# A change to a kernel

A Trainium2 kernel in raw Bass. Each change is traced through the code before it is run; then its result is given, and at the end why.

## The inputs

From the reference program:

~~~python
D_MODEL = 1024
BATCH = 1
SEQ = 512
DEPTH = 2
HEAD_DIM = 64
N_HEADS = D_MODEL // HEAD_DIM
BRANCH_WIDTH = N_HEADS * HEAD_DIM
N_MIXERS = 2
DILATED_PAIRS = ((128, 1), (512, 4), (2048, 16))
N_DIL_GROUPS = len(DILATED_PAIRS)
T5_BUCKETS = 32
T5_MAX_DISTANCE = 1024
GRID_W = 64
NA_ROWS = 8
NA_COLS = 16
NA_COL_BLOCK = 16
NA_SLAB = NA_COL_BLOCK + NA_COLS
RMS_EPS = 1e-6
NEG_INF = -1e30
N_A_LAYERS = (DEPTH + N_MIXERS - 1) // N_MIXERS
N_B_LAYERS = DEPTH // N_MIXERS
A_IN_COLS = N_DIL_GROUPS * 3 * BRANCH_WIDTH + BRANCH_WIDTH
B_IN_COLS = 4 * BRANCH_WIDTH
DEPTH_2 = 1
RWKV_HEADS = 8
RWKV_HEAD_DIM = 64
RWKV_WIDTH = RWKV_HEADS * RWKV_HEAD_DIM
DECAY_LORA = 64
ICLR_LORA = 64
GN_EPS = 64e-5
ATT_HEADS = 8
ATT_HEAD_DIM = 64
ATT_WIDTH = ATT_HEADS * ATT_HEAD_DIM
KV_LATENT = 128
IDX_HEADS = 8
IDX_HEAD_DIM = 64
TOPK_MAX = 256
Q_BLOCK = 128
NUM_BUCKETS = 32
MAX_DISTANCE = 128
NORM_EPS = 1e-6
N_SHIFT = 3 * RWKV_WIDTH + DECAY_LORA + ICLR_LORA
def setup_inputs(seed=0):
    out = dict(first_inputs(seed))
    for name, value in second_inputs(seed + 1).items():
        if name != "x":
            out[name + "_2"] = value
    return out
def setup_inputs(seed=0):
    import zlib
    import numpy as np
    out = dict(_drawn_inputs(seed))
    spreads = {}
    factors = {'norm_gain': 8.0,
     'a_q_gain': 8.0,
     'a_k_gain': 8.0,
     't5_bias': 8.0,
     'b_q_gain': 8.0,
     'b_k_gain': 8.0,
     'b_rpb': 7.016,
     'ada_b_2': 5.012,
     'norm_g_2': 4.584,
     'w2_2': 7.31,
     'a0_2': 2.811,
     'k_k_2': 49.984,
     'k_a_2': 4.95,
     'lnx_g_2': 64.0,
     'lnx_b_2': 200.0,
     'kv_norm_g_2': 24.944,
     'w_uk_2': 3.067,
     'rel_bias_2': 42.914,
     'w0_2': 3.783}
    for name, (base, spread) in spreads.items():
        noise = np.random.default_rng([zlib.crc32(name.encode()), seed]).standard_normal(out[name].shape)
        drawn = base * np.exp(spread * noise) if base else spread * noise
        out[name] = __import__('jax').numpy.asarray(drawn.astype(out[name].dtype))
    for name, factor in factors.items():
        out[name] = (out[name] * factor).astype(out[name].dtype)
    return out
~~~

## The kernel

This version passes the check below. Parts that the changes do not touch are left out, as marked.

~~~python
from contextlib import ExitStack
import numpy as np
import concourse.bass as bass
from concourse import mybir
F32 = mybir.dt.float32
F32R = mybir.dt.float32r
ALU = mybir.AluOpType
ACT = mybir.ActivationFunctionType
P = 128
SEQ = 512
D = 1024
KT = D // P
HEADS = 16
HD = 64
# ... lines 15 to 19 left out
NEG = -1e30
HUGE = 3e38
# ... lines 22 to 31 left out
C_REL = 640
CH = 64
LINE = 16
# ... lines 35 to 65 left out
        at = 0
# ... lines 67 to 71 left out
        half, exact = T5_BUCKETS // 2, T5_BUCKETS // 4
# ... lines 73 to 107 left out
    T.held = []
    nc.all_engine_barrier()
def col(tile, k):
    return tile[:, k:k + 1]
def stage_in(nc, T, I):
    with ExitStack() as ctx:
        sb = lambda n, s: ctx.enter_context(nc.sbuf_tensor(n, s, F32))
        sem = lambda n: T.sem(n)
# ... lines 116 to 135 left out
        at = {8 * REL: REL}
# ... lines 137 to 230 left out
def split_product(nc, out, lh, ll, rh, rl, first, last):
    nc.tensor.matmul(out, lh, rl, start=first, stop=False)
    nc.tensor.matmul(out, ll, rh, start=False, stop=False)
    return nc.tensor.matmul(out, lh, rh, start=False, stop=last)
def attention_layer(nc, T, I, L):
# ... lines 236 to 239 left out
    NR = NQK + (2 if L.turn_v else 1)
    VB = 0 if L.turn_v else G
    RING = L.ring
    RAW = L.raw
    SLOTS = 8
    EARLY = 2
    ROWS = 4
    STEPS = PAIRS * ROWS
    VW = G * P
    name = L.name
    w_in = I[L.w_in][0].rearrange("(k p) n -> p k n", p=P)
    w_out = I[L.w_out][0].rearrange("(k p) n -> p k n", p=P)
    X, Y, HH, HL = L.x, L.y, T.HH, T.HL
# ... lines 253 to 289 left out
    with ExitStack() as ctx:
        sb = lambda n, s: ctx.enter_context(nc.sbuf_tensor(f"{name}_{n}", s, F32))
        pb = lambda n, s: ctx.enter_context(nc.psum_tensor(f"{name}_{n}", s, F32))
        rb = lambda n, s: ctx.enter_context(nc.sbuf_tensor(f"{name}_{n}", s, F32R))
        sem = lambda n: T.sem(f"{name}_{n}")
        raw = sb("w_raw", [P, RAW, KT, P])
        wh, wl = rb("w_high", [P, RING + VB, KT, P]), rb("w_low", [P, RING + VB, KT, P])
        qk = sb("qk", [P, 2, NQK, SEQ])
        vt = sb("v", [P, 2, 4, VW])
# ... lines 299 to 302 left out
        rn = sb("rn", [P, SEQ])
        bias = sb("bias", [P, BH, L.bias_cols])
        logits = sb("logits", [P, 2, max(L.max_cols, SEQ)])
        probs = sb("probs", [P, 2, L.max_cols])
        pt = sb("pt", [P, 2, L.max_cols // P, P])
        gains = sb("gains", [P, NQK])
        ngain = T.norm_gain[:, L.index, :]
        peak = sb("peak", [P, 4])
        total = sb("total", [P, 2])
        inv = sb("inv", [P, 2])
# ... lines 313 to 328 left out
        ps_s = pb("scores", [P, L.score_banks, 512])
        ps_pt = pb("turned", [P, 2, 512])
        ps_ss = pb("ss", [P, 512])
        s_small = sem("gains_in")
        s_w = [sem(f"w{i}") for i in range(RAW)]
        s_wh, s_wl = sem("w_high"), sem("w_low")
# ... lines 335 to 337 left out
        s_bm = sem("bias_masked")
        s_nsq, s_nss, s_nln, s_nr, s_ht, s_h = sem("nsq"), sem("nss"), sem("nln"), sem("nr"), sem("ht"), sem("h")
        s_g, s_acc = sem("gains_ready"), sem("squares_added")
        s_proj, s_pf = sem("projected"), sem("proj_free")
# ... lines 342 to 345 left out
        s_S, s_l1, s_l2 = sem("scores_ready"), sem("peak_a"), sem("logits_ready")
        s_exp = sem("probs_ready")
        s_Ta, s_Tb, s_pa, s_pbk = sem("turned_a"), sem("turned_b"), sem("pt_a"), sem("pt_b")
        s_O, s_rc, s_pn = sem("o_ready"), sem("inv_ready"), sem("probs_normal")
        s_y = sem("y_kept")
# ... lines 351 to 355 left out
            def load(n):
                sp.dma_start(raw[:, n % RAW, :, :], block_src(order[n])).then_inc(s_w[n % RAW], 16)
# ... lines 358 to 543 left out
            def split_high(b):
                n = place[b]
                act.wait_ge(s_w[n % RAW], 16 * (n // RAW + 1))
                wait_slot_free(act, b)
                nc.scalar.activation(wh[:, slot_of(b), :, :], raw[:, n % RAW, :, :], ACT.Copy).then_inc(s_wh, 1)
# ... lines 549 to 586 left out
            def exps(t, h):
                A, p, r = 2 * t + h, t // ROWS, t % ROWS
                n = P * len(L.chunks[r])
                act.wait_ge(s_l2, A + 1)
                if t and L.masked:
                    act.wait_ge(s_pn, A - 1)
                elif t:
                    act.wait_ge(s_Tb, A - 1)
                into = raw_probs if L.masked else probs
                nc.scalar.activation(into[:, h, 0:n], logits[:, h, 0:n], ACT.Exp, scale=-1.0,
                                     bias=col(peak, 2 * h + 1), accum_out=col(total, h)).then_inc(s_exp, 1)
                if r == ROWS - 1 and 2 * p + h + BH < HEADS:
                    load_bias(2 * p + h + BH)
# ... lines 600 to 611 left out
            def keep_pt(t, h):
                A = 2 * t + h
                n = L.act_chunks(h, len(L.chunks[t % ROWS]))
                if n == 0:
                    return
                bank, c0 = L.turn_at(h, 0)
                act.wait_ge(s_Ta, t + 1 if L.bank_per_head else A + 1)
                if t:
                    act.wait_ge(s_O, t)
                nc.scalar.activation(pt[:, h, 0:n, :], ps_pt[:, bank, c0:c0 + n * P].rearrange("p (c n) -> p c n", n=P),
                                     ACT.Copy).then_inc(s_pa, 1)
# ... lines 623 to 696 left out
            def mask(head):
                pool.wait_ge(s_bias[head % BH], 16 * (head // BH + 1))
                if head >= BH:
                    q, h = divmod(head - BH, 2)
                    pool.wait_ge(s_l2, SLOTS * q + SLOTS - 1 + h)
                for c0, w, r0, m0 in L.mask_plan:
                    nc.gpsimd.tensor_tensor(bias[:, head % BH, c0:c0 + w], raw_bias[:, head % BH, r0:r0 + w],
                                            T.band[:, m0:m0 + w], ALU.add).then_inc(s_bm, 1)
# ... lines 705 to 796 left out
            def invert(t, h):
                A = 2 * t + h
                dve.wait_ge(s_exp, A + 1)
                if t and L.masked:
                    dve.wait_ge(s_pn, A - 1)
                nc.vector.reciprocal(col(inv, h), col(total, h)).then_inc(s_rc, 1)
# ... lines 803 to 808 left out
            def keep_pt(t, h):
                A = 2 * t + h
                n = len(L.chunks[t % ROWS])
                n0 = L.act_chunks(h, n)
                if n0 == n:
                    return
                bank, c0 = L.turn_at(h, n0)
                dve.wait_ge(s_Tb, t + 1 if L.bank_per_head else A + 1)
                if t:
                    dve.wait_ge(s_O, t)
                nc.vector.tensor_copy(pt[:, h, n0:n, :],
                                      ps_pt[:, bank, c0:c0 + (n - n0) * P].rearrange("p (c n) -> p c n", n=P)).then_inc(s_pbk, 1)
            def keep_y(t):
                p, r = divmod(t, ROWS)
                bank, c0 = L.o_at(t)
                dve.wait_ge(s_O, t + 1)
                nc.vector.tensor_tensor(Y[:, p, r * P:(r + 1) * P][:, ::-1], ps_pt[:, bank, c0:c0 + P],
                                        gate[:, p % 2, r * P:(r + 1) * P][:, ::-1], ALU.mult).then_inc(s_y, 1)
# ... lines 827 to 901 left out
    L.name, L.index, L.groups = "a", 0, 3
    L.w_in, L.w_out = "a_w_in", "a_w_out"
# ... lines 904 to 912 left out
    L.at = [0, 0, 1, 2, 3, 3, 4, 5, 6, 6, 7]
    L.masked = False
# ... lines 915 to 933 left out
    L.name, L.index, L.groups = "b", 1, 1
    L.w_in, L.w_out = "b_w_in", "b_w_out"
# ... lines 936 to 942 left out
    L.at = [0, 2, 4, 6, 7]
    L.masked = True
# ... lines 945 to 963 left out
class Ring:
    def __init__(self, nc, T, name, tile, blocks):
        self.slots, self.tile, self.blocks = tile.shape[1], tile, blocks
        self.sems = [T.sem(f"{name}_w{i}") for i in range(self.slots)]
        count, self.value = [0] * self.slots, []
# ... lines 969 to 971 left out
    def load(self, eng, n):
        for dst, src in self.blocks[n]:
            eng.dma_start(dst(self.tile[:, n % self.slots]), src).then_inc(self.sems[n % self.slots], 16)
    def wait(self, eng, n):
        eng.wait_ge(self.sems[n % self.slots], self.value[n])
    def at(self, n):
# ... lines 978 to 980 left out
C_COLS = dict(pr=0, pk=512, pv=1024, wdad=1536, za=1664, q=2176, ckv=2688, zb=2816, qi=3328, ki=3840, wi=3904,
              ga=3912, gb=4936)
C_SHIFTED = 13
# ... lines 984 to 989 stand in the diff
        sb = lambda n, s: ctx.enter_context(nc.sbuf_tensor(f"m_{n}", s, F32))
        pb = lambda n, s: ctx.enter_context(nc.psum_tensor(f"m_{n}", s, F32))
        sem = lambda n: T.sem(f"m_{n}")
        rb = lambda n, s: ctx.enter_context(nc.sbuf_tensor(f"m_{n}", s, F32R))
        SPLIT = 3
        wt = sb("wt", [P, 6, KT, P])
        wh, wl = rb("w_high", [P, SPLIT, KT, P]), rb("w_low", [P, SPLIT, KT, P])
        wwi, wit = sb("wwi", [P, KT, 8]), sb("wit", [8, SEQ])
        wwh, wwl = rb("wwi_high", [P, KT, 8]), rb("wwi_low", [P, KT, 8])
        ht = sb("ht", [P, 2, SEQ])
        ng = T.norm_gain[:, 2, :]
        scl = sb("scl", [P, KT])
# ... lines 1002 to 1010 stand in the diff
        s_proj, s_take = sem("projected"), sem("taken")
        s_hf, s_hh, s_wh, s_wl, s_wi = sem("h_full"), sem("h_high"), sem("w_high"), sem("w_low"), sem("wwi_split")
        s_lsq, s_lss, s_lr = sem("lat_sq"), sem("lat_ss"), sem("lat_r")
        w_in = I["w_in_2"][0].rearrange("(k p) n -> p k n", p=P)
        blocks = []
        plan = []
        for kind in ("ckv", "ki", "qi"):
            n = 4 if kind == "qi" else 1
            for j in range(n):
                plan.append((kind, TILE0[kind] + j))
                c0 = C_COLS[kind] + j * P
                if kind == "ki":
                    blocks.append([(lambda w: w[:, :, 0:HD], w_in[:, :, c0:c0 + HD]),
                                   (lambda w: w[:, :, HD:P], w_in[:, :, c0:c0 + HD])])
                else:
# ... lines 1026 to 1031 stand in the diff
            for n in range(min(ring.slots, len(blocks))):
                ring.load(sp, n)
            with nc.allow_non_contiguous_dma(reason="per-feature vectors, once"):
                sp.dma_start(latg[:, :], I["kv_norm_g_2"][0].rearrange("(d o) -> d o", o=1)).then_inc(s_latg, 16)
                sp.dma_start(wwi[:, :, :], w_in[:, :, C_COLS["wi"]:C_COLS["wi"] + 8]).then_inc(s_wwi, 16)
# ... lines 1037 to 1045 stand in the diff
                for k in range(KT):
                    if u == 0:
                        pe.wait_ge(s_h, k + 1)
                    mm = split_product(nc, ps[:, u % 2, :], wh[:, u % SPLIT, k, :], wl[:, u % SPLIT, k, :], HH[:, k, :],
                                       HL[:, k, :], k == 0, k == KT - 1)
                mm.then_inc(s_proj, 1)
# ... lines 1052 to 1067 stand in the diff
            def split_high(u):
                ring.wait(act, u)
                if u >= SPLIT:
                    act.wait_ge(s_proj, u - SPLIT + 1)
                nc.scalar.activation(wh[:, u % SPLIT, :, :], ring.at(u), ACT.Copy).then_inc(s_wh, 1)
# ... lines 1073 to 1108 left out
        def _(dve):
# ... lines 1110 to 1120 left out
                if k:
                    h_low(k - 1)
            h_low(KT - 1)
# ... lines 1124 to 1129 stand in the diff
                    nc.vector.scalar_tensor_tensor(out=out, in0=src, scalar=latg[:, 0:1], in1=rn[:, :], op0=ALU.mult,
                                                   op1=ALU.mult).then_inc(s_take, 1)
                elif kind == "qi":
                    dve.wait_ge(s_proj, u + 1)
                    nc.vector.tensor_copy(v(out)[:, :, ::-1], v(src)).then_inc(s_take, 1)
# ... lines 1135 to 1228 stand in the diff
                nonlocal stepped
                for _ in range(issue[pos]):
                    if stepped == NU * KT:
                        return
                    u, k = divmod(stepped, KT)
                    if k == 0:
                        pe.wait_ge(s_wl, u + 1)
                        if u >= 2:
                            pe.wait_ge(s_pt_k, u - 1)
                    mm = split_product(nc, ps_p[:, u % 2, :], wh[:, u % SPLIT, k, :], wl[:, u % SPLIT, k, :],
                                       T.HH[:, k, :], T.HL[:, k, :], k == 0, k == KT - 1)
# ... lines 1240 to 1299 stand in the diff
                    act.wait_ge(s_proj, u - SPLIT + 1)
                nc.scalar.activation(wh[:, u % SPLIT, :, :], wraw[:, u % RAW, :, :], ACT.Copy).then_inc(s_wh, 1)
            def take(u):
                kind, tile, _ = plan[u]
                src = ps_p[:, u % 2, :]
                act.wait_ge(s_proj, u + 1)
# ... lines 1306 to 1308 left out
                else:
                    n = u - 4
                    if n == 0:
                        act.wait_ge(s_onemu, 1)
# ... lines 1313 to 1315 left out
                    nc.scalar.activation(now[:, n % 2, :], src, ACT.Copy, scale=col(one_mu, tile))
                    nc.scalar.activation(before[:, n % 2, 1:SEQ], src[:, 0:SEQ - 1], ACT.Copy,
# ... lines 1318 to 1352 stand in the diff
            def split_low(u):
                pool.wait_ge(s_wh, u + 1)
                nc.gpsimd.tensor_tensor(wl[:, u % SPLIT, :, :], wraw[:, u % RAW, :, :], wh[:, u % SPLIT, :, :],
                                        ALU.subtract).then_inc(s_wl, 1)
            def after(pos):
                for u in done_at[pos]:
                    if u + SPLIT < NU:
                        split_low(u + SPLIT)
                    if u >= 4:
                        n = u - 4
# ... lines 1363 to 1460 stand in the diff
    NP = 4
    HB = 2
    C0 = float(np.exp(-0.5))
    PR, PK, PV, WA = TILE0["pr"], TILE0["pk"], TILE0["pv"], TILE0["wdad"]
    STEPS = [("mt", "v"), ("nt", "v"), ("pq", "v"), ("at", "s"), ("bt", "s"), ("kt", "s"), ("vt", "s"), ("m0", "v")]
# ... lines 1466 to 1470 left out
    per = {e: sum(HB for _, x in STEPS if x == e) for e in "vs"}
    where = {name: i for i, (name, _) in enumerate(STEPS)}
    BANKS = 4
    with ExitStack() as ctx:
        sb = lambda n, s: ctx.enter_context(nc.sbuf_tensor(f"r_{n}", s, F32))
        pb = lambda n, s: ctx.enter_context(nc.psum_tensor(f"r_{n}", s, F32))
        sem = lambda n: T.sem(f"r_{n}")
        bd = {n: sb("bd_" + n, [P, NCH, P]) for n in ("a", "b", "k", "bh", "kh", "v")}
        mt, nt, X, XT, Z, vt = (sb(n, [P, NCH, P]) for n in ("mt", "nt", "x", "xt", "z", "vt"))
        qt = sb("qt", [P, NCH, CH])
        xat, gg, bt, kc = (sb(n, [P, 2, NCH, P]) for n in ("xat", "gg", "bt", "kc"))
        ptm = sb("pt", [P, 2, NCH, CH])
# ... lines 1483 to 1491 left out
        part = lambda n: masks[:, CONST_COLS[n][0]:CONST_COLS[n][0] + CONST_COLS[n][1]]
        T.before, T.upto, T.pairs = part("before"), part("upto"), part("pairs")
        T.levels = part("levels").rearrange("p (n t) -> p n t", t=P)
        ps_m = [pb(f"m{n}", [P, 4, P]) for n in range(BANKS)]
        ps_u, ps_h, ps_y, ps_e = pb("u", [P, 512]), pb("h", [P, 512]), pb("y", [P, 512]), pb("e", [P, 512])
# ... lines 1497 to 1500 left out
        s_take = {"v": sem("taken_v"), "s": sem("taken_s")}
# ... lines 1502 to 1944 left out
def merge(nc, T, I, out):
    X, HH, HL, Y = T.X0, T.HH, T.HL, T.Y
    BANKS = 6
    SPLIT = 3
    with ExitStack() as ctx:
        sb = lambda n, s: ctx.enter_context(nc.sbuf_tensor(f"f_{n}", s, F32))
        pb = lambda n, s: ctx.enter_context(nc.psum_tensor(f"f_{n}", s, F32))
        sem = lambda n: T.sem(f"f_{n}")
        rb = lambda n, s: ctx.enter_context(nc.sbuf_tensor(f"f_{n}", s, F32R))
# ... lines 1954 to 1959 left out
        part = sb("part", [P, 2, SEQ])
        msum = sb("msum", [P, 2, SEQ])
        sq, rn = sb("sq", [P, 2, SEQ]), sb("rn", [P, SEQ])
        fg = sb("fg", [P, KT])
        otok = Y[:, :, :].rearrange("p (r h) n -> p r (h n)", r=4)
        ps = [pb(f"p{n}", [P, 512]) for n in range(BANKS)]
        ps_ss = pb("ss", [P, 512])
        s_small = sem("small")
        s_proj, s_exp, s_step, s_take = sem("projected"), sem("exp"), sem("step"), sem("taken")
        s_y, s_m = sem("gated"), sem("merged")
        s_wh, s_wl, s_yh, s_yl, s_mh, s_ml = (
            sem(n) for n in ("w_high", "w_low", "y_high", "y_low", "merged_high", "merged_low"))
        s_acc = sem("squares_added")
        s_sq, s_ss, s_ln, s_r, s_o, s_turn, s_tok = (
            sem(n) for n in ("sq", "ss", "ln", "r", "o", "turned", "token_major"))
        s_out = T.stored
        w_in = I["w_in_2"][0].rearrange("(k p) n -> p k n", p=P)
# ... lines 1977 to 1979 left out
        blocks, plan = [], []
# ... lines 1981 to 2038 left out
            def split_high(b):
                ring.wait(act, b)
                if b >= SPLIT:
                    act.wait_ge(s_proj, last_use[b - SPLIT] + 1)
                nc.scalar.activation(wh[:, b % SPLIT, :, :], ring.at(b), ACT.Copy).then_inc(s_wh, 1)
# ... lines 2044 to 2155 left out
def build(nc, I, out):
    I["scr_a"] = nc.dram_tensor("scr_a", [HEADS, A_ROWS * REL], F32, kind="Internal").ap()
    I["scr_b"] = nc.dram_tensor("scr_b", [HEADS, 8, B_Y, 8], F32, kind="Internal").ap()
    I["scr_c"] = nc.dram_tensor("scr_c", [8, C_REL], F32, kind="Internal").ap()
    with ExitStack() as ctx:
        sb = lambda n, s: ctx.enter_context(nc.sbuf_tensor(n, s, F32))
        T = Space()
        T.held = []
        def sem(name):
            T.held.append(nc.alloc_semaphore(name=name))
# ... lines 2166 to 2171 stand in the diff
        T.X0, T.Y = sb("X0", [P, KT, SEQ]), sb("Y", [P, KT, SEQ])
        T.HH, T.HL = (ctx.enter_context(nc.sbuf_tensor(n, [P, KT, SEQ], F32R)) for n in ("h_high", "h_low"))
        T.pair_ones_r = ctx.enter_context(nc.sbuf_tensor("pair_ones_r", [P, P], F32R))[:, :]
        T.eps = sb("eps", [P, LINE])
        T.norm_gain = sb("norm_gain", [P, 4, KT])
        T.rn = sb("rn", [P, SEQ])
        T.mod_lines = sb("mod", [P, 2 * LINE])
        T.mod, T.wi = T.mod_lines[:, 0:MODS], sb("wi", [P, 2 * LINE])
        T.causal = part("causal")
# ... lines 2181 to 2183 left out
        retire(nc, T)
        attention_layer(nc, T, I, layer_b(T, I))
# ... lines 2186 to 2192 stand in the diff
                sparse_attention(nc, T, I)
                retire(nc, T)
# ... lines 2195 to 2203 left out
    arrays, I = {}, {}
# ... lines 2205 to 2207 left out
        I[name] = nc.dram_tensor(f"in_{name}_dram", a.shape, _mybir.dt.from_np(a.dtype), kind="ExternalInput").ap()
# ... lines 2209 to 2212 left out
~~~

## The check

Each version is built for the chip and then run in the instruction-level simulator with its race detector on. The run must end, and the outputs must be finite and agree with the reference within bounds. A version can fail by a data race, a semaphore race, a deadlock, NaN or inf, wrong values, a read of memory that it has not written, or a refusal by the build. The simulator fills memory that was never written with NaN and refuses most reads of bytes that still belong to an earlier tile.

## Change 1, to the kernel above

~~~diff
--- before.py
+++ after.py
@@ -984,6 +984,9 @@
 TILE0 = dict(pr=0, pk=4, pv=8, wdad=12, q=13, ckv=17, qi=18, ki=22)
 C_TILES = 23
 GN_EPS = 64e-5
+S_RAW = 3
+S_PLAN = [(kind, TILE0[kind] + j, C_COLS[kind] + j * P) for kind in ("q", "pr", "pk", "pv", "wdad")
+          for j in range(1 if kind == "wdad" else 4)]
 def modulated_projections(nc, T, I):
     X, HH, HL = T.X0, T.HH, T.HL
     with ExitStack() as ctx:
@@ -1002,9 +1005,10 @@
         sq = sb("sq", [P, 1, SEQ])
         rn = sb("rn", [P, SEQ])
         latg = sb("latg", [P, 1])
-        ps_mod = pb("mod", [P, 512])
+        ps_mod, ps_wi = pb("mod", [P, 512]), pb("wi", [P, 512])
         ps = pb("proj", [P, 2, 512])
         ps_ss = pb("ss", [P, 512])
+        s_wip, s_wit = sem("wi_product"), sem("wi_kept")
         s_latg, s_wwi = sem("latent_gain"), sem("wwi")
         s_mod, s_modk = sem("mod"), sem("mod_kept")
         s_nln, s_ht, s_h = sem("lat_ln"), sem("ht"), sem("h")
@@ -1026,6 +1030,7 @@
                     blocks.append([(whole, w_in[:, :, c0:c0 + P])])
         ring = Ring(nc, T, "m", wt, blocks)
         NU = len(plan)
+        WI_AT = 3
         block = ctx.enter_context(nc.Block())
         @block.sync
         def _(sp):
@@ -1037,9 +1042,29 @@
             for n in range(ring.slots, len(blocks)):
                 sp.wait_ge(s_wl, n - ring.slots + 1)
                 ring.load(sp, n)
+            sp.dma_start(T.wuk[:, :], I["w_uk_2"][0].rearrange("c h d -> c (h d)")).then_inc(T.s_kvw, 16)
+            sp.dma_start(T.wuv[:, :], I["w_uv_2"][0].rearrange("c h d -> c (h d)")).then_inc(T.s_kvw, 16)
+            for u in range(S_RAW):
+                c0 = S_PLAN[u][2]
+                sp.dma_start(T.wraw[:, u, :, :], w_in[:, :, c0:c0 + P]).then_inc(T.s_wr[u], 16)
+            for h in range(8):
+                sp.dma_start(T.table[:, h, :], bass.AP(tensor=I["scr_c"].tensor, offset=h * C_REL,
+                                                       ap=[[1, P], [1, 512]])).then_inc(T.s_tab, 16)
         @block.tensor
         def _(pe):
             for u in range(NU):
+                if u == WI_AT:
+                    pe.wait_ge(s_wi, 2)
+                    for k in range(KT):
+                        mm = split_product(nc, ps_wi[0:8, :], wwh[:, k, :], wwl[:, k, :], HH[:, k, :], HL[:, k, :], k == 0,
+                                           k == KT - 1)
+                    mm.then_inc(s_wip, 1)
+                if u == WI_AT + 1:
+                    pe.wait_ge(s_wit, 1)
+                    for i in range(4):
+                        mm = nc.tensor.transpose(ps_mod[:, 32 + 8 * i:40 + 8 * i], wit[:, i * P:(i + 1) * P],
+                                                 T.ident[0:8, 0:8])
+                    mm.then_inc(s_mod, 1)
                 pe.wait_ge(s_wl, u + 1)
                 if u >= 2:
                     pe.wait_ge(s_take, u - 1)
@@ -1052,16 +1077,6 @@
                 if plan[u][0] == "ckv":
                     pe.wait_ge(s_lsq, 1)
                     nc.tensor.matmul(ps_ss[:, :], T.ones, sq[:, 0, :], start=True, stop=True).then_inc(s_lss, 1)
-            pe.wait_ge(s_take, NU - 1)
-            pe.wait_ge(s_wi, 2)
-            for k in range(KT):
-                mm = split_product(nc, ps[0:8, NU % 2, :], wwh[:, k, :], wwl[:, k, :], HH[:, k, :], HL[:, k, :], k == 0,
-                                   k == KT - 1)
-            mm.then_inc(s_proj, 1)
-            pe.wait_ge(s_take, NU + 1)
-            for i in range(4):
-                mm = nc.tensor.transpose(ps_mod[:, 32 + 8 * i:40 + 8 * i], wit[:, i * P:(i + 1) * P], T.ident[0:8, 0:8])
-            mm.then_inc(s_mod, 1)
         @block.scalar
         def _(act):
             nc.scalar.preload_act_table_set(LN_EXP_SET)
@@ -1124,6 +1139,12 @@
             dve.wait_ge(s_latg, 16)
             v = lambda a: a.rearrange("p (r j) -> p r j", j=P)
             for u, (kind, tile) in enumerate(plan):
+                if u == WI_AT:
+                    dve.wait_ge(s_wip, 1)
+                    nc.vector.tensor_copy(v(wit[:, :])[:, :, ::-1], v(ps_wi[0:8, :])).then_inc(s_wit, 1)
+                if u == WI_AT + 1:
+                    dve.wait_ge(s_mod, 1)
+                    nc.vector.tensor_copy(T.wi[:, :], ps_mod[:, 32:64])
                 src, out = ps[:, u % 2, :], T.tile(tile)
                 if kind == "ckv":
                     dve.wait_ge(s_lr, 1)
@@ -1135,94 +1156,81 @@
                 else:
                     dve.wait_ge(s_proj, u + 1)
                     nc.vector.tensor_copy(out, src).then_inc(s_take, 1)
-            dve.wait_ge(s_proj, NU + 1)
-            nc.vector.tensor_copy(v(wit[:, :])[:, :, ::-1], v(ps[0:8, NU % 2, :])).then_inc(s_take, 1)
-            dve.wait_ge(s_mod, 1)
-            nc.vector.tensor_copy(T.wi[:, :], ps_mod[:, 32:64]).then_inc(s_take, 1)
 TOPK = 128
 REMOVED = -3e38
 def sparse_attention(nc, T, I):
     QI, KI, Q, LAT = TILE0["qi"], TILE0["ki"], TILE0["q"], TILE0["ckv"]
-    AH = 8
-    units = [(i, h) for i in range(4) for h in range(AH)]
-    NUN = len(units)
+    AH, HP = 8, 4
+    STEPS = 4 * HP
+    index = [(i, j) for i in range(1, 4) for j in range(HP)]
+    NI = len(index)
+    ROUNDS = TOPK // 8
     with ExitStack() as ctx:
         sb = lambda n, s: ctx.enter_context(nc.sbuf_tensor(f"s_{n}", s, F32))
         pb = lambda n, s: ctx.enter_context(nc.psum_tensor(f"s_{n}", s, F32))
         sem = lambda n: T.sem(f"s_{n}")
-        wuk, wuv = sb("wuk", [P, 512]), sb("wuv", [P, 512])
         rb = lambda n, s: ctx.enter_context(nc.sbuf_tensor(f"s_{n}", s, F32R))
+        wuk, wuv, wraw, table = T.wuk, T.wuv, T.wraw, T.table
+        SPLIT, RAW = 3, S_RAW
         kt, vt = sb("kt", [P, 4, SEQ]), sb("vt", [P, 4, 512])
         score = sb("score", [P, 3, SEQ])
         drop = score
-        SPLIT, RAW = 3, 3
-        wraw = sb("w_raw", [P, RAW, KT, P])
         wh, wl = rb("w_high", [P, SPLIT, KT, P]), rb("w_low", [P, SPLIT, KT, P])
-        mu, one_mu = sb("mu", [P, C_SHIFTED]), sb("one_mu", [P, C_SHIFTED])
         now, before = sb("now", [P, 2, SEQ]), T.Y[:, 2:4, :]
+        bm = T.Y[:, 0:2, :]
+        logits, probs = sb("logits", [P, 2, SEQ]), sb("probs", [P, 2, SEQ])
+        relu = [probs, logits]
+        pt = [sb("pt", [P, 4, P]), T.rn[:, :].rearrange("p (c n) -> p c n", n=P)]
         top = sb("top", [P, 2, 8])
-        table = sb("table", [P, AH, 512])
-        bm = T.Y[:, 0:2, :]
-        logits, probs, pt = sb("logits", [P, 2, SEQ]), sb("probs", [P, 2, SEQ]), sb("pt", [P, 4, P])
-        relu = probs
-        peak, total, inv = sb("peak", [P, 2]), sb("total", [P, 2]), sb("inv", [P, 2])
-        ytok = T.rn[:, 0:2 * P].rearrange("p (n t) -> p n t", t=P)
+        peak, total, inv = sb("peak", [P, LINE]), sb("total", [P, LINE]), sb("inv", [P, LINE])
+        mu, one_mu = sb("mu", [P, LINE]), sb("one_mu", [P, LINE])
         ps_p = pb("proj", [P, 2, 512])
-        ps_s = pb("scores", [P, 2, 512])
-        ps_a = ps_s
-        ps_pt = pb("turned", [P, 512])
-        ps_o, ps_y = pb("o", [P, 512]), pb("y", [P, 512])
-        s_w, s_tab = sem("w"), sem("table")
+        ps_s, ps_pt = pb("scores", [P, 2, 512]), pb("turned", [P, 2, 512])
+        ps_o = pb("o", [P, 2, 512])
         s_kv, s_kvk = sem("kv"), sem("kv_kept")
         s_ix, s_rl, s_sc = sem("index"), sem("relu"), sem("score")
         s_top, s_rep, s_drop = sem("top8"), sem("removed"), sem("drop")
         s_bm = sem("bias_masked")
-        s_S, s_l, s_exp, s_T, s_pt, s_O, s_rc, s_o, s_YT, s_y = (
-            sem(n) for n in ("scores", "logits", "probs", "turned", "pt", "o", "inv", "o_kept", "y_turned", "y_kept"))
-        index = [(i, h) for i in range(1, 4) for h in range(AH)]
+        s_S, s_l, s_exp, s_rc, s_pn, s_T, s_pt, s_O, s_y = (
+            sem(n) for n in ("scores", "logits", "probs", "inv", "probs_normal", "turned", "pt", "o", "y_kept"))
         s_mu, s_onemu, s_wh, s_wl = sem("mu"), sem("one_minus_mu"), sem("w_high"), sem("w_low")
-        s_wr = [sem(f"w_raw{i}") for i in range(RAW)]
+        s_wr = T.s_wr
         s_proj, s_pt_k, s_mix, s_zero = sem("projected"), sem("parts_kept"), sem("mixed"), sem("zero")
         w_in = I["w_in_2"][0].rearrange("(k p) n -> p k n", p=P)
-        plan = [(kind, TILE0[kind] + j, C_COLS[kind] + j * P) for kind in ("q", "pr", "pk", "pv", "wdad")
-                for j in range(1 if kind == "wdad" else 4)]
+        plan = S_PLAN
         NU = len(plan)
-        issue = [1] * (len(index) - 1) + [1 + KT]
-        rest = NU * KT - sum(issue)
-        issue += [rest * (g + 1) // NUN - rest * g // NUN for g in range(NUN)]
+        issue = [3] * (NI - 1) + [7]
+        rest, slots = NU * KT - sum(issue), 2 * STEPS + 1
+        issue += [rest * (g + 1) // slots - rest * g // slots for g in range(slots)]
         done_at, total_steps = [], 0
         for n in issue:
             done_at.append([u for u in range(NU) if total_steps < (u + 1) * KT <= total_steps + n])
             total_steps += n
+        done_at.append([])
+        part_at = lambda t, part: NI + 2 * t + part
+        added = lambda n, h: (AH + 1) * (n // HP) + 2 * (n % HP) + h + 1
+        masked = lambda i: (AH + 1) * i
+        half = lambda h: slice(h * HD, (h + 1) * HD)
         block = ctx.enter_context(nc.Block())
         @block.sync
         def _(sp):
-            def load(u):
+            with nc.allow_non_contiguous_dma(reason="per-feature vector, once"):
+                sp.dma_start(mu[:, 0:C_SHIFTED], I["shift_mu_2"][0].rearrange("(k p) -> p k", p=P)).then_inc(s_mu, 16)
+            for u in range(RAW, NU):
                 c0 = plan[u][2]
+                sp.wait_ge(s_wl, u - RAW + 1)
                 sp.dma_start(wraw[:, u % RAW, :, :], w_in[:, :, c0:c0 + P]).then_inc(s_wr[u % RAW], 16)
-            sp.dma_start(wuk[:, :], I["w_uk_2"][0].rearrange("c h d -> c (h d)")).then_inc(s_w, 16)
-            sp.dma_start(wuv[:, :], I["w_uv_2"][0].rearrange("c h d -> c (h d)")).then_inc(s_w, 16)
-            for h in range(AH):
-                sp.dma_start(table[:, h, :], bass.AP(tensor=I["scr_c"].tensor, offset=h * C_REL,
-                                                     ap=[[1, P], [1, 512]])).then_inc(s_tab, 16)
-                if h < RAW:
-                    load(h)
-            with nc.allow_non_contiguous_dma(reason="per-feature vector, once"):
-                sp.dma_start(mu[:, :], I["shift_mu_2"][0].rearrange("(k p) -> p k", p=P)).then_inc(s_mu, 16)
-            for u in range(RAW, NU):
-                sp.wait_ge(s_wl, u - RAW + 1)
-                load(u)
         @block.tensor
         def _(pe):
-            pe.wait_ge(s_w, 32)
+            pe.wait_ge(T.s_kvw, 32)
             for n in range(8):
-                if n >= 2:
-                    pe.wait_ge(s_kvk, n - 1)
+                if n >= 4:
+                    pe.wait_ge(s_kvk, n - 3)
+                out = (ps_s if n % 4 < 2 else ps_pt)[:, n % 2, :]
                 if n < 4:
-                    mm = nc.tensor.matmul(ps_a[:, n % 2, :], wuk[:, n * P:(n + 1) * P], T.tile(LAT), start=True, stop=True)
+                    mm = nc.tensor.matmul(out, wuk[:, n * P:(n + 1) * P], T.tile(LAT), start=True, stop=True)
                 else:
-                    mm = nc.tensor.matmul(ps_a[:, n % 2, :], T.tile(LAT)[:, (n - 4) * P:(n - 3) * P], wuv[:, :], start=True,
-                                          stop=True)
+                    mm = nc.tensor.matmul(out, T.tile(LAT)[:, (n - 4) * P:(n - 3) * P], wuv[:, :], start=True, stop=True)
                 mm.then_inc(s_kv, 1)
             stepped = 0
             def steps(pos):
@@ -1240,60 +1248,56 @@
                     if k == KT - 1:
                         mm.then_inc(s_proj, 1)
                     stepped += 1
-            for n, (i, h) in enumerate(index):
-                w = (i + 1) * P
-                hp = slice(h % 2 * HD, (h % 2 + 1) * HD)
+            def head_pair(out, queries, keys, i, done):
+                for c in range(i + 1):
+                    for h in range(2):
+                        mm = nc.tensor.matmul(out[:, h, c * P:(c + 1) * P], queries[half(h), i * P:(i + 1) * P],
+                                              keys[half(h), c * P:(c + 1) * P], start=True, stop=True)
+                        if c == i:
+                            mm.then_inc(done, 1)
+            def turn(t, h):
+                pe.wait_ge(s_pn, 2 * t + h + 1)
+                if t:
+                    pe.wait_ge(s_pt, 2 * (t - 1) + h + 1)
+                for c in range(t // HP + 1):
+                    mm = nc.tensor.transpose(ps_pt[:, h, c * P:(c + 1) * P], probs[:, h, c * P:(c + 1) * P], T.ident)
+                mm.then_inc(s_T, 1)
+            def apply_v(t):
+                i, j = divmod(t, HP)
+                pe.wait_ge(s_pt, 2 * t + 2)
+                if t >= 2:
+                    pe.wait_ge(s_y, t - 1)
+                for c in range(i + 1):
+                    for h in range(2):
+                        mm = nc.tensor.matmul(ps_o[half(h), t % 2, 0:P], vt[:, c, (2 * j + h) * HD:(2 * j + h + 1) * HD],
+                                              pt[h][:, c, :], start=(c == 0), stop=(c == i))
+                mm.then_inc(s_O, 1)
+            for n, (i, j) in enumerate(index):
                 if n < 2:
-                    pe.wait_ge(s_kvk, 8)
+                    pe.wait_ge(s_kvk, 6 + 2 * n)
                 else:
-                    pe.wait_ge(s_rl, n - 1)
-                nc.tensor.matmul(ps_a[:, n % 2, 0:w], T.tile(QI + h // 2)[hp, i * P:(i + 1) * P], T.tile(KI)[hp, 0:w],
-                                 start=True, stop=True).then_inc(s_ix, 1)
+                    pe.wait_ge(s_rl, 2 * (n - 1))
+                head_pair(ps_pt if n % 2 else ps_s, T.tile(QI + j), T.tile(KI), i, s_ix)
                 steps(n)
-            pe.wait_ge(s_rl, len(index))
-            for g in range(NUN + 4):
-                if g < NUN:
-                    i, h = units[g]
-                    hp = slice(h % 2 * HD, (h % 2 + 1) * HD)
-                    if g == 0:
+            pe.wait_ge(s_rl, 2 * NI)
+            for t in range(STEPS + 1):
+                if t < STEPS:
+                    if t == 0:
                         pe.wait_ge(s_pt_k, 4)
-                    if g >= 2:
-                        pe.wait_ge(s_l, g - 1)
-                    nc.tensor.matmul(ps_s[:, g % 2, 0:(i + 1) * P], T.tile(Q + h // 2)[hp, i * P:(i + 1) * P],
-                                     kt[hp, h // 2, 0:(i + 1) * P], start=True, stop=True).then_inc(s_S, 1)
-                    steps(len(index) + g)
-                if 1 <= g <= NUN:
-                    n = g - 1
-                    pe.wait_ge(s_exp, n + 1)
-                    if n:
-                        pe.wait_ge(s_pt, n)
-                    for c in range(units[n][0] + 1):
-                        mm = nc.tensor.transpose(ps_pt[:, c * P:(c + 1) * P], probs[:, n % 2, c * P:(c + 1) * P], T.ident)
-                    mm.then_inc(s_T, 1)
-                if 2 <= g <= NUN + 1:
-                    n = g - 2
-                    i, h = units[n]
-                    pe.wait_ge(s_pt, n + 1)
-                    if n:
-                        pe.wait_ge(s_o, n)
-                    for c in range(i + 1):
-                        mm = nc.tensor.matmul(ps_o[:, 0:HD], pt[:, c, :], vt[:, c, h * HD:(h + 1) * HD], start=(c == 0),
-                                              stop=(c == i))
-                    mm.then_inc(s_O, 1)
-                if g >= 4 and g % 2 == 0:
-                    n = (g - 4) // 2
-                    if n < NUN // 2:
-                        pe.wait_ge(s_o, 2 * n + 2)
-                        if n:
-                            pe.wait_ge(s_y, n)
-                        nc.tensor.transpose(ps_y[:, 0:P], ytok[:, n % 2, :], T.ident).then_inc(s_YT, 1)
+                    else:
+                        pe.wait_ge(s_l, 2 * t)
+                    head_pair(ps_s, T.tile(Q + t % HP), kt[:, t % HP, :], t // HP, s_S)
+                steps(part_at(t, 0))
+                if t:
+                    turn(t - 1, 0)
+                    turn(t - 1, 1)
+                if t < STEPS:
+                    steps(part_at(t, 1))
+                if t:
+                    apply_v(t - 1)
         @block.scalar
         def _(act):
             nc.scalar.preload_act_table_set(LN_EXP_SET)
-            for n in range(8):
-                act.wait_ge(s_kv, n + 1)
-                dst = kt[:, n, :] if n < 4 else vt[:, n - 4, :]
-                nc.scalar.activation(dst, ps_a[:, n % 2, :], ACT.Copy).then_inc(s_kvk, 1)
             def split_high(u):
                 act.wait_ge(s_wr[u % RAW], 16 * (u // RAW + 1))
                 if u >= SPLIT:
@@ -1318,35 +1322,53 @@
                                          scale=col(mu, tile)).then_inc(s_pt_k, 1)
                 if u + SPLIT < NU:
                     split_high(u + SPLIT)
-            for u in range(SPLIT):
+            def keep_pt(t, h):
+                w = t // HP + 1
+                act.wait_ge(s_T, 2 * t + h + 1)
+                if t:
+                    act.wait_ge(s_O, t)
+                nc.scalar.activation(pt[h][:, 0:w, :], ps_pt[:, h, 0:w * P].rearrange("p (c n) -> p c n", n=P),
+                                     ACT.Copy).then_inc(s_pt, 1)
+            def exps(t, h):
+                w = (t // HP + 1) * P
+                act.wait_ge(s_l, 2 * t + h + 1)
+                nc.scalar.activation(probs[:, h, 0:w], logits[:, h, 0:w], ACT.Exp, scale=-1.0, bias=col(peak, h),
+                                     accum_out=col(total, h)).then_inc(s_exp, 1)
+            def divide(t, h):
+                w = (t // HP + 1) * P
+                act.wait_ge(s_rc, 2 * t + h + 1)
+                nc.scalar.activation(probs[:, h, 0:w], probs[:, h, 0:w], ACT.Copy, scale=col(inv, h)).then_inc(s_pn, 1)
+            split_high(0)
+            for n in range(8):
+                act.wait_ge(s_kv, n + 1)
+                dst = kt[:, n, :] if n < 4 else vt[:, n - 4, :]
+                src = (ps_s if n % 4 < 2 else ps_pt)[:, n % 2, :]
+                nc.scalar.activation(dst, src, ACT.Copy).then_inc(s_kvk, 1)
+            for u in range(1, SPLIT):
                 split_high(u)
-            for n, (i, h) in enumerate(index):
-                act.wait_ge(s_ix, n + 1)
-                if n >= 2:
-                    act.wait_ge(s_sc, n - 1)
-                nc.scalar.activation(relu[:, n % 2, 0:(i + 1) * P], ps_a[:, n % 2, 0:(i + 1) * P], ACT.Relu).then_inc(s_rl, 1)
+            for n, (i, j) in enumerate(index):
+                w = (i + 1) * P
+                for h in range(2):
+                    act.wait_ge(s_ix, 2 * n + h + 1)
+                    if n >= 2:
+                        act.wait_ge(s_sc, added(n - 2, h))
+                    src = (ps_pt if n % 2 else ps_s)[:, h, 0:w]
+                    nc.scalar.activation(relu[n % 2][:, h, 0:w], src, ACT.Relu).then_inc(s_rl, 1)
                 for u in done_at[n]:
                     take(u)
-            act.wait_ge(s_sc, len(index))
-            for g in range(NUN + 1):
-                if g < NUN:
-                    w = (units[g][0] + 1) * P
-                    act.wait_ge(s_l, g + 1)
-                    if g >= 2:
-                        act.wait_ge(s_T, g - 1)
-                        act.wait_ge(s_rc, g - 1)
-                    nc.scalar.activation(probs[:, g % 2, 0:w], logits[:, g % 2, 0:w], ACT.Exp, scale=-1.0,
-                                         bias=col(peak, g % 2), accum_out=col(total, g % 2)).then_inc(s_exp, 1)
-                if g:
-                    n = g - 1
-                    w = units[n][0] + 1
-                    act.wait_ge(s_T, n + 1)
-                    if n:
-                        act.wait_ge(s_O, n)
-                    nc.scalar.activation(pt[:, 0:w, :], ps_pt[:, 0:w * P].rearrange("p (c n) -> p c n", n=P),
-                                         ACT.Copy).then_inc(s_pt, 1)
-                if g < NUN:
-                    for u in done_at[len(index) + g]:
+            act.wait_ge(s_sc, added(NI - 1, 1))
+            for t in range(STEPS + 1):
+                for u in done_at[part_at(t, 0)]:
+                    take(u)
+                for h in range(2):
+                    if t:
+                        keep_pt(t - 1, h)
+                    if t < STEPS:
+                        exps(t, h)
+                if t < STEPS:
+                    for h in range(2):
+                        divide(t, h)
+                    for u in done_at[part_at(t, 1)]:
                         take(u)
         @block.gpsimd
         def _(pool):
@@ -1363,98 +1385,108 @@
                         pool.wait_ge(s_pt_k, u + 1)
                         nc.gpsimd.tensor_tensor(T.tile(plan[u][1]), now[:, n % 2, :], before[:, n % 2, :],
                                                 ALU.add).then_inc(s_mix, 1)
+            def mask(t, h):
+                i, j = divmod(t, HP)
+                w = (i + 1) * P
+                pool.wait_ge(s_drop, i)
+                if t > HP:
+                    pool.wait_ge(s_l, 2 * (t - 1) + h + 1)
+                nc.gpsimd.tensor_tensor(bm[:, h, 0:w], table[:, 2 * j + h, 512 - w:512], drop[:, i - 1, 0:w],
+                                        ALU.add).then_inc(s_bm, 1)
             nc.gpsimd.memset(before[:, :, 0:1], 0.0).then_inc(s_zero, 1)
             for u in range(SPLIT):
                 split_low(u)
             pool.wait_ge(s_mu, 16)
             nc.gpsimd.tensor_scalar(one_mu[:, :], mu[:, :], -1.0, 1.0, ALU.mult, ALU.add).then_inc(s_onemu, 1)
-            for pos in range(len(index)):
+            for pos in range(NI):
                 after(pos)
-            pool.wait_ge(s_tab, 16 * AH)
-            for n, (i, h) in enumerate(units):
-                if i:
-                    w = (i + 1) * P
-                    pool.wait_ge(s_drop, i)
-                    if n >= AH + 2:
-                        pool.wait_ge(s_l, n - 1)
-                    nc.gpsimd.tensor_tensor(bm[:, n % 2, 0:w], table[:, h, 512 - w:512], drop[:, i - 1, 0:w],
-                                            ALU.add).then_inc(s_bm, 1)
-                after(len(index) + n)
+            pool.wait_ge(T.s_tab, 16 * AH)
+            for t in range(STEPS + 1):
+                after(part_at(t, 0))
+                if HP <= t + 1 < STEPS:
+                    mask(t + 1, 0)
+                    mask(t + 1, 1)
+                if t < STEPS:
+                    after(part_at(t, 1))
         @block.vector
         def _(dve):
-            def attend(g):
-                if g < NUN:
-                    i, h = units[g]
-                    w = (i + 1) * P
-                    if i == 0:
-                        dve.wait_ge(s_tab, 16 * AH)
-                        b = table[:, h, 512 - w:512]
-                    else:
-                        dve.wait_ge(s_bm, g - AH + 1)
-                        b = bm[:, g % 2, 0:w]
-                    dve.wait_ge(s_S, g + 1)
-                    if g >= 2:
-                        dve.wait_ge(s_exp, g - 1)
-                    nc.vector.tensor_tensor_reduce(logits[:, g % 2, 0:w], ps_s[:, g % 2, 0:w], b, -1.0, HUGE, ALU.add,
-                                                   ALU.min, col(peak, g % 2)).then_inc(s_l, 1)
-                if 1 <= g <= NUN:
-                    n = g - 1
-                    dve.wait_ge(s_exp, n + 1)
-                    if n >= 2:
-                        dve.wait_ge(s_o, n - 1)
-                    nc.vector.reciprocal(col(inv, n % 2), col(total, n % 2)).then_inc(s_rc, 1)
-                if 2 <= g <= NUN + 1:
-                    n = g - 2
-                    h = units[n][1]
-                    dve.wait_ge(s_O, n + 1)
-                    dve.wait_ge(s_rc, n + 1)
-                    if n >= 4:
-                        dve.wait_ge(s_YT, (n - 2) // 2)
-                    nc.vector.tensor_scalar(ytok[:, n // 2 % 2, h % 2 * HD:(h % 2 + 1) * HD], ps_o[:, 0:HD],
-                                            col(inv, n % 2), None, ALU.mult).then_inc(s_o, 1)
-                if g >= 4 and g % 2 == 0:
-                    n = (g - 4) // 2
-                    if n < NUN // 2:
-                        i, h = units[2 * n]
-                        dve.wait_ge(s_YT, n + 1)
-                        nc.vector.tensor_copy(T.Y[:, 4 + h // 2, i * P:(i + 1) * P][:, ::-1], ps_y[:, 0:P]).then_inc(s_y, 1)
-            for n, (i, h) in enumerate(index):
+            done = 0
+            def add_index(n, h):
+                i, j = index[n]
                 w = (i + 1) * P
-                dve.wait_ge(s_rl, n + 1)
-                if n:
-                    dve.wait_ge(s_sc, n)
-                if h == 0:
-                    nc.vector.tensor_scalar(score[:, i - 1, 0:w], relu[:, n % 2, 0:w], col(T.wi, 8 * i + h), None,
-                                            ALU.mult).then_inc(s_sc, 1)
+                sc, weight = score[:, i - 1, 0:w], col(T.wi, AH * i + 2 * j + h)
+                dve.wait_ge(s_rl, 2 * n + h + 1)
+                if j == 0 and h == 0:
+                    nc.vector.tensor_scalar(sc, relu[n % 2][:, h, 0:w], weight, None, ALU.mult).then_inc(s_sc, 1)
                 else:
-                    nc.vector.scalar_tensor_tensor(out=score[:, i - 1, 0:w], in0=relu[:, n % 2, 0:w],
-                                                   scalar=col(T.wi, 8 * i + h), in1=score[:, i - 1, 0:w], op0=ALU.mult,
+                    dve.wait_ge(s_sc, added(n, h) - 1)
+                    nc.vector.scalar_tensor_tensor(out=sc, in0=relu[n % 2][:, h, 0:w], scalar=weight, in1=sc, op0=ALU.mult,
                                                    op1=ALU.add).then_inc(s_sc, 1)
-            dve.wait_ge(s_sc, len(index))
-            for i in range(1, 4):
+            def add_causal(i):
                 part = score[:, i - 1, i * P:(i + 1) * P]
+                dve.wait_ge(s_sc, masked(i) - 1)
                 nc.vector.tensor_tensor(part, part, T.causal, ALU.add).then_inc(s_sc, 1)
-            dve.wait_ge(s_sc, len(index) + 3)
-            done = 0
-            at = 0
-            for i in range(1, 4):
-                w = (i + 1) * P
-                sc = score[:, i - 1, 0:w]
-                for r in range(TOPK // 8):
+            def top_rounds(count):
+                nonlocal done
+                for _ in range(count):
+                    i, r = divmod(done, ROUNDS)
+                    i += 1
+                    sc = score[:, i - 1, 0:(i + 1) * P]
+                    if r == 0:
+                        dve.wait_ge(s_sc, masked(i))
                     if done:
                         dve.wait_ge(s_rep, done)
                     nc.vector.max(top[:, done % 2, :], sc).then_inc(s_top, 1)
                     dve.wait_ge(s_top, done + 1)
                     nc.vector.match_replace(sc, top[:, done % 2, :], sc, REMOVED).then_inc(s_rep, 1)
                     done += 1
-                    if r % 2 == 1:
-                        attend(at)
-                        at += 1
-                dve.wait_ge(s_rep, done)
-                nc.vector.tensor_scalar(drop[:, i - 1, 0:w], sc, REMOVED / 2, NEG, ALU.is_gt, ALU.mult).then_inc(s_drop, 1)
-            while at < NUN + 4:
-                attend(at)
-                at += 1
+                    if r == ROUNDS - 1:
+                        dve.wait_ge(s_rep, done)
+                        nc.vector.tensor_scalar(drop[:, i - 1, 0:(i + 1) * P], sc, REMOVED / 2, NEG, ALU.is_gt,
+                                                ALU.mult).then_inc(s_drop, 1)
+            def soft_peak(t, h):
+                i, j = divmod(t, HP)
+                w = (i + 1) * P
+                if i == 0:
+                    bias = table[:, 2 * j + h, 512 - w:512]
+                else:
+                    dve.wait_ge(s_bm, 2 * (t - HP) + h + 1)
+                    bias = bm[:, h, 0:w]
+                dve.wait_ge(s_S, 2 * t + h + 1)
+                if t:
+                    dve.wait_ge(s_exp, 2 * (t - 1) + h + 1)
+                nc.vector.tensor_tensor_reduce(logits[:, h, 0:w], ps_s[:, h, 0:w], bias, -1.0, HUGE, ALU.add, ALU.min,
+                                               col(peak, h)).then_inc(s_l, 1)
+            def invert(t, h):
+                dve.wait_ge(s_exp, 2 * t + h + 1)
+                if t:
+                    dve.wait_ge(s_pn, 2 * (t - 1) + h + 1)
+                nc.vector.reciprocal(col(inv, h), col(total, h)).then_inc(s_rc, 1)
+            def keep_y(t):
+                i, j = divmod(t, HP)
+                dve.wait_ge(s_O, t + 1)
+                nc.vector.tensor_copy(T.Y[:, 4 + j, i * P:(i + 1) * P][:, ::-1], ps_o[:, t % 2, 0:P]).then_inc(s_y, 1)
+            for n, (i, j) in enumerate(index):
+                for h in range(2):
+                    add_index(n, h)
+                if j == HP - 1:
+                    add_causal(i)
+                if i > 1:
+                    top_rounds(2)
+            dve.wait_ge(T.s_tab, 16 * AH)
+            for t in range(STEPS + 2):
+                if t < STEPS:
+                    for h in range(2):
+                        soft_peak(t, h)
+                if t >= 2:
+                    keep_y(t - 2)
+                if t < 2 * HP:
+                    top_rounds(2)
+                if t < STEPS:
+                    for h in range(2):
+                        invert(t, h)
+                if t < 2 * HP:
+                    top_rounds(2)
 def bd_halves(t):
     return [t[0:HD, :, 0:HD], t[HD:P, :, HD:P]]
 def recurrent(nc, T, I):
@@ -2166,6 +2198,8 @@
             return T.held[-1]
         T.sem = sem
         T.stored = nc.alloc_semaphore(name="stored")
+        T.s_kvw, T.s_tab = nc.alloc_semaphore(name="kv_weights"), nc.alloc_semaphore(name="rel_table")
+        T.s_wr = [nc.alloc_semaphore(name=f"sparse_w{i}") for i in range(S_RAW)]
         T.consts = sb("consts", [P, CONST_COLS["all"][1]])
         part = lambda n: T.consts[:, CONST_COLS[n][0]:CONST_COLS[n][0] + CONST_COLS[n][1]]
         T.ident, T.ones, T.pair_ones = part("ident"), part("ones"), part("pair_ones")
@@ -2186,7 +2220,11 @@
         retire(nc, T)
         with nc.sbuf_tensor("rwkv_in", [P, C_SHIFTED, SEQ], F32) as rw:
             T.rw = rw
-            with nc.sbuf_tensor("sparse_in", [P, C_TILES - C_SHIFTED, SEQ], F32) as sp_in:
+            with nc.sbuf_tensor("sparse_in", [P, C_TILES - C_SHIFTED, SEQ], F32) as sp_in, \
+                    nc.sbuf_tensor("sparse_table", [P, 8, 512], F32) as T.table, \
+                    nc.sbuf_tensor("sparse_w_raw", [P, S_RAW, KT, P], F32) as T.wraw, \
+                    nc.sbuf_tensor("sparse_wuk", [P, 512], F32) as T.wuk, \
+                    nc.sbuf_tensor("sparse_wuv", [P, 512], F32) as T.wuv:
                 T.tile = lambda t: rw[:, t, :] if t < C_SHIFTED else sp_in[:, t - C_SHIFTED, :]
                 modulated_projections(nc, T, I)
                 retire(nc, T)
~~~

### Trace

1. The diff in order.
 - `S_RAW`, `S_PLAN`: the 17-unit plan moves to module level.
 - Modulated, declarations: new bank `ps_wi`, semaphores `s_wip` and `s_wit`.
 - Modulated, sync: prefetch into `T.wuk`, `T.wuv`, `T.wraw`, `T.table` on `T.s_kvw`, `T.s_wr`, `T.s_tab`.
 - Modulated, PE and DVE: the wi product goes to u = 3, its transposes to u = 4; the tail goes.
 - Sparse, declarations: head pairs, relu in `probs` and `logits`, second `pt` in `T.rn`, `peak`, `total`, `inv`, `mu`, `one_mu` at `[P, LINE]`; PSUM proj 2, scores 2, turned 2, o 2.
 - Sparse, sync: `mu[:, 0:C_SHIFTED]` loaded first, then raw units from 3.
 - Sparse, PE, ACT, Pool, DVE: new `head_pair`, `turn`, `apply_v`, `divide`, `mask`, `top_rounds`.
 - Build: persistent semaphores and four outer tiles.

2. Space. PSUM is 5 banks in the first phase and 8 in the second, of 8.
 - Printed global tiles: X0, Y, HH, HL 65536; pair_ones_r 512; eps 64; norm_gain 128; rn 2048; mod 128; wi 128; at least four 512-byte constants, 2048. Sum 70592.
 - Outer tiles: 26624 + 20480 + 16384 + 12288 + 4096 = 79872.
 - Modulated local: 24576 + 24576 + 256 + 2048 + 512 + 4096 + 32 + 2048 + 2048 + 4 = 60196. Total 210660.
 - Sparse local: kt and vt 16384, score 6144, wh and wl 24576, now 4096, logits and probs 8192, pt 2048, top 64, five lines of 64 = 320. Sum 61824, total 212288.
 - The old sparse phase was 212096 by the same count. 208 KiB is 212992. The full width of `consts` is left out, so the sum is a lower bound; growth is 192 bytes and no overrun is shown.

3. Can the wi product hang the first phase? NU = 6 (ckv, ki, qi ×4). At u = 3 PE waits `s_wi >= 2`. The code that raises it is left out; the printed `split_high(5)` needs `s_proj >= 3`, reached by u = 2, so that stage cannot block it. PE raises `s_wip`; DVE at u = 3 copies and raises `s_wit`, then waits for projection 4, which PE issues without needing `s_wit`. At u = 4 PE has `s_wit = 1`, transposes and raises `s_mod`; DVE waits for it. `s_take` now counts only units, matching `pe.wait_ge(s_take, u - 1)`. Closed.

4. Do the prefetches survive `retire`? Their semaphores come from `nc.alloc_semaphore`, outside `T.held`. Consumers wait for 32 on `T.s_kvw`, 128 on `T.s_tab` and 16 on each `T.s_wr`, all full totals. By the Trainium skill's DMA page only the full increment proves landing, so these are sound. A second load of a raw slot waits for `s_wl >= u - RAW + 1`, which follows the split's wait on the first load. The writer of `scr_c` is left out.

5. KV and index banks. kv n = 0, 1 use ps_s, 2, 3 ps_pt, 4, 5 ps_s, 6, 7 ps_pt. n >= 4 waits `s_kvk >= n - 3`, the previous user. Index n = 0 waits 6, which frees ps_s; n = 1 waits 8; n = 2 waits `s_rl >= 2`; n = 11 waits 20, both reads of n = 9. Closed.

6. `s_sc` counts. `added(0,0)` = 1, `added(3,1)` = 8, causal makes 9 = `masked(1)`, `added(4,0)` = 10, `added(11,1)` = 26, causal 27 = `masked(3)`. `dve.wait_ge(s_sc, added(n, h) - 1)` orders each read-modify-write. Rounds: n = 4..11 gives 16, the whole of i = 1; t = 0..7 gives 32, i = 2 by t = 3 and i = 3 by t = 7. `mask(4, h)` needs drop 1, `mask(8, h)` drop 2, `mask(12, h)` drop 3: all come before the soft_peak that uses them. Closed.

7. Unit pacing. `issue` sums 33 + 7 = 40 over the index, so five units are issued before `pe.wait_ge(s_pt_k, 4)` at t = 0. The remaining 96 steps go over 33 slots; positions reach 12 + 32 = 44, and the appended empty list covers 45. ACT takes at the same positions. No cycle.

8. Attention, t = 0, 5, 15. `exps(t, h)` overwrites probs after `keep_pt(t-1, h)` has waited `s_T >= 2(t-1)+h+1`. `divide` waits `s_rc`, `turn` waits `s_pn`. `keep_pt` waits `s_O >= t`; `turn` waits the old `s_pt`. At t = 5 these are 9 or 10 for `s_T`, and 5 for `s_O`. `apply_v(15)` waits `s_pt` 32 and `s_y` 14. `keep_y(15)` comes in DVE trip 17, the last of `STEPS + 2`. `total` is rewritten only after `divide` saw `s_rc`. The two heads of `ps_o` start in different 32-partition quadrants, and the Trainium skill's PSUM page makes accumulation bits separate per quadrant. Closed.

9. Who writes each column of the widened lines? `peak`, `total` and `inv` are touched only through `col(.., h)`. `mu` is now `sb("mu", [P, LINE])`, with LINE = 16. Its only writer is `sp.dma_start(mu[:, 0:C_SHIFTED], ...)`, with C_SHIFTED = 13: columns 0 to 12. Pool keeps the line `nc.gpsimd.tensor_scalar(one_mu[:, :], mu[:, :], -1.0, 1.0, ALU.mult, ALU.add)`. With the old shape `[P, C_SHIFTED]` that read 13 columns, all loaded. It now reads 16.

10. Does anything fill columns 13 to 15 first? The gpsimd block has one memset, of `before[:, :, 0:1]`, which is T.Y. `pool.wait_ge(s_mu, 16)` waits only for the 13-column load. ACT reads `mu` through `col(mu, tile)` with shifted tiles below 13 and writes none of it. `mu` is a fresh tile of this phase, so its last three columns are unwritten, or hold bytes of an earlier phase's tile. The read occurs once, on every schedule, after the three initial splits and long before any output. The values of `one_mu` 13 to 15 feed nothing, but the read itself is what the check refuses.

11. Weighing. Synchronisation, counts, banks and the prefetch close on the printed lines. The one certain fault is the 16-column read of the 13-column `mu`. The forecast is a refused read of memory this version never wrote, at the `one_mu` instruction.

Verdict before the run: it reads memory that it has not written, or goes out of bounds (chance of passing: 7 in 100).

### Result

The version read memory that it had not written, or went out of bounds.

~~~text
RuntimeError: Attempt to read data for sbuf tensor s_mu (id: 102) accessed memory that's partially uninitialized
~~~

## Trying a fix

Steps 9 and 10 found this fault. The message's `s_mu` is the SBUF tensor of `sb("mu", [P, LINE])`, prefixed `s_`; its id 102 is only a handle. "Partially uninitialized" fits 13 loaded columns of 16. Both operands of Pool's `tensor_scalar` need the load's bound, `C_SHIFTED`.

~~~diff
--- before.py
+++ after.py
@@ -1398,5 +1398,6 @@
                 split_low(u)
             pool.wait_ge(s_mu, 16)
-            nc.gpsimd.tensor_scalar(one_mu[:, :], mu[:, :], -1.0, 1.0, ALU.mult, ALU.add).then_inc(s_onemu, 1)
+            nc.gpsimd.tensor_scalar(one_mu[:, 0:C_SHIFTED], mu[:, 0:C_SHIFTED], -1.0, 1.0, ALU.mult,
+                                    ALU.add).then_inc(s_onemu, 1)
             for pos in range(NI):
                 after(pos)
~~~

Pool now reads exactly the 13 columns that the wait on `s_mu` covers, and shifted tiles below 13 use only those columns of `one_mu`. The padded lines, every semaphore count and the space total stay unchanged. The old run stopped at this early read, so a race or a wrong value in the new attention schedule could still show. The recounted waits there close, which makes a pass the likelier outcome. Chance of passing: 83 in 100.

The patched version passed the check.

The run confirms that the 13-column bound closes the refused read; it was a simulator run, and the patched version was not run on a chip. The patch cures the fault: three unwritten columns are no longer read. It adds no order, changes no count, and gives up no overlap and no part of change 1. No other printed line reads a padded column of these lines: `peak`, `total` and `inv` go through `col`.

## Why change 1 failed

The deciding rule is stated under "The check": a version can fail by a read of memory that it has not written; here the read was refused although the result of the three columns is not used. Before the change both tiles were `[P, C_SHIFTED]`, so the full slice and the load covered the same columns.

On a chip the three extra columns would yield three unused columns of `one_mu`: the printed uses take one column each, for shifted tiles below 13. This elementwise work keeps each column apart, so only the checker objects. The chip behaviour is not run.

The trace in hindsight. Steps 9 and 10 decided it and hold.

Step 8 joins the numbers of two calls. For t = 5 it says "9 or 10 for `s_T`, and 5 for `s_O`". Trip 5 runs `keep_pt(4, h)`, which waits `s_T` 9 or 10 and `s_O >= 4`; `s_O >= 5` belongs to `keep_pt(5, h)` in trip 6. The conclusion is untouched.

The space totals of step 2 rest partly on the left-out width of `consts`, step 3 on the left-out code that raises `s_wi`, and step 4 on the left-out writer of `scr_c`. The patched version differs from the failing one in that one statement and passes. So space is settled by the build, and prefetch, semaphore counts and deadlock are settled for the simulator only.

To carry over. When a tile is padded to a round width and its load is narrowed to the real columns, check every read of that tile, a remaining `[:, :]` above all, against the columns actually written.
